# A change to a kernel

A Trainium2 kernel in raw Bass. Each change is traced through the code before it is run; then its result is given, and at the end why.

## The inputs

From the reference program:

~~~python
D_MODEL = 1024
BATCH = 1
SEQ = 256
DEPTH = 1
RET_HEADS = 4
RET_V_DIM = D_MODEL // 2 // RET_HEADS
RET_QK_DIM = RET_V_DIM // 2
RET_CHUNK = 128
ATT_HEAD_DIM = 64
ATT_HEADS = D_MODEL // 2 // ATT_HEAD_DIM
DILATED_CONFIGS = ((128, 1), (512, 4), (2048, 16))
N_EXPERTS = 16
EC_CAPACITY_FACTOR = 2
D_FF_EXPERT = 2048
RET_QK_W = RET_HEADS * RET_QK_DIM
RET_V_W = RET_HEADS * RET_V_DIM
ATT_W = ATT_HEADS * ATT_HEAD_DIM
MIX_WIDTH = RET_V_W + ATT_W
IN_PROJ_WIDTH = 2 * RET_QK_W + 2 * RET_V_W + 3 * ATT_W
RMS_EPS = 1e-6
GN_EPS = 1e-5
MASK_VALUE = -1e30
DEPTH_2 = 2
P_DIM = 256
D_FF = 2816
ML_HEADS = 4
ML_QK_DIM = 64
ML_V_DIM = 128
ML_CHUNK = 64
SW_Q_HEADS = 8
SW_KV_HEADS = 2
SW_HEAD_DIM = 64
WINDOW = 128
REL_BUCKETS = 32
REL_MAX_DIST = 128
EPS = 1e-6
ML_QK_W = ML_HEADS * ML_QK_DIM
ML_V_W = ML_HEADS * ML_V_DIM
SW_Q_W = SW_Q_HEADS * SW_HEAD_DIM
SW_KV_W = SW_KV_HEADS * SW_HEAD_DIM
_drawn_inputs = setup_inputs
def setup_inputs(seed=0):
    out = dict(first_inputs(seed))
    for name, value in second_inputs(seed + 1).items():
        if name != "x":
            out[name + "_2"] = value
    return out
def setup_inputs(seed=0):
    import zlib
    import numpy as np
    out = dict(_drawn_inputs(seed))
    spreads = {}
    factors = {'g_pre_mix': 3.146,
     'g_post_ffn': 8.0,
     'b_igate_2': 200.0,
     'ml_out_norm_2': 3.366,
     'q_norm_2': 8.0,
     'k_norm_2': 8.0,
     'sinks_2': 198.662,
     'ple_norm_2': 52.507,
     'rel_bias_2': 2.764,
     'ffn2_norm_2': 3.596}
    for name, (base, spread) in spreads.items():
        noise = np.random.default_rng([zlib.crc32(name.encode()), seed]).standard_normal(out[name].shape)
        drawn = base * np.exp(spread * noise) if base else spread * noise
        out[name] = __import__('jax').numpy.asarray(drawn.astype(out[name].dtype))
    for name, factor in factors.items():
        out[name] = (out[name] * factor).astype(out[name].dtype)
    return out
~~~

## The kernel

This version passes the check below. Parts that the changes do not touch are left out, as marked.

~~~python
import numpy as np
import concourse.bass as bass
from concourse import mybir
from contextlib import ExitStack
F32 = mybir.dt.float32
ROUNDED = mybir.dt.float32r
ALU = mybir.AluOpType
ACT = mybir.ActivationFunctionType
AX = mybir.AxisListType
P = 128
D = 1024
TOK = 256
NT = TOK // P
KT = D // P
# ... lines 15 to 17 left out
NE, CAP, FE = 16, 32, 2048
GROUP = 4
NQ = NE // GROUP
# ... lines 21 to 27 left out
SLOT = 2048
# ... lines 29 to 40 left out
POS_WOUT = _pos
POS_LAYER = POS_WOUT + 4
# ... lines 43 to 45 left out
FIRST_SLOT = [POS_IN[name, half] for name, _ in IN_PIECES for half in range(2)] + list(range(POS_WOUT, POS_LAYER))
OUT_ORDER = list(range(4, KT)) + list(range(4))
BIG = 8
BIG_SLOT = 2 * SLOT
EXPERT_SLOTS = 12
LATE_BANK = (0, 1, 6, 7)
GROUP_SLOTS = GROUP * EXPERT_SLOTS
MOE_SLOTS = NE * EXPERT_SLOTS
# ... lines 54 to 124 left out
class InOrder:
# ... lines 126 to 131 left out
    def wait_ge(self, signal, value):
        self.settle()
        self.program.wait_ge(signal, value)
    def run(self, instruction, *args, **kwargs):
        self.settle()
        self.open = True
        return instruction(*args, **kwargs)
    def loop(self, turns, first=0):
        self.settle()
        with self.program.Fori(first, turns) as i:
            yield i
            self.settle()
def build(nc, a, const, skew, mod_rows, out):
    ctx = ExitStack()
    with ctx:
        S = Signals(nc, ctx)
        def sb(name, shape):
            return ctx.enter_context(nc.sbuf_tensor(name, shape, F32))
        def sb_rounded(name, shape):
            return ctx.enter_context(nc.sbuf_tensor(name, shape, ROUNDED))
        ring = sb("ring", [P, R, SLOT])
# ... lines 153 to 158 left out
        early = nc.alloc_sbuf_tensor_at("early", [P, 4 * TOK], F32, offset=hid_at)
# ... lines 160 to 166 left out
        zeros = sb("zeros", [P, TOK])
# ... lines 168 to 183 left out
        onehot_rounded = nc.alloc_sbuf_tensor_at("onehot_rounded", [P, NT, NE, CAP], ROUNDED, offset=arena_at + 4 * ONEHOT_AT)
        PS = ctx.enter_context(nc.psum_tensor("PS", [P, 8, 512], F32))
        class Region:
            def __init__(self, at):
                self.at = at
            def take(self, *dims):
                n = int(np.prod(dims))
                v = arena[:, self.at:self.at + n]
                self.at += n
                assert self.at <= ARENA, self.at
                if len(dims) == 2:
                    v = v.rearrange("p (a b) -> p a b", a=dims[0])
                elif len(dims) == 3:
                    v = v.rearrange("p (a b c) -> p a b c", a=dims[0], b=dims[1])
                return v
        def con(name, a_=None):
            at, n = CONST_AT[name]
            v = cst[:, at:at + n]
            return v.rearrange("p (a b) -> p a b", a=a_) if a_ else v
        def p_(name):
            at, n = PAR_AT[name]
            return cur[:, at:at + n]
        ident = con("ident")
        def slot(pos, *dims):
            n = int(np.prod(dims))
            v = ring[:, pos % R, 0:n]
# ... lines 210 to 218 stand in the diff
            elif m < 7:
                v = moe_ring[:, m - 4, :]
            else:
                v = turned_and_rows
            return v.rearrange("p (a b) -> p a b", a=dims[0])
        first = Region(0)
        mod = first.take(6, D)
        moe_start = 5 * D
# ... lines 227 to 231 left out
        g_pre_rows = Region(first.at).take(P)[0:KT, :]
        bucket = Region(first.at + P).take(3 * P)
# ... lines 234 to 245 left out
        att_bias = early[:, 0:NT * TOK].rearrange("p (t n) -> p t n", t=NT)
        rep = early[0:SW_H, NT * TOK:NT * TOK + 3 * P]
# ... lines 248 to 253 left out
        router = Region(0)
        w_router = router.take(KT, NE)
        e_hT = router.take(4, P)
        gated_e = router.take(NT, 4 * CAP)
        GT_e = router.take(TOK)
        assert router.at == ONEHOT_AT
        onehot = router.take(NT, NE * CAP).rearrange("p t (e c) -> p t e c", e=NE)
        gated = router.take(NT, NE * CAP).rearrange("p t (e c) -> p t e c", e=NE)
        xe = router.take(KT, CAP)
        aff = router.take(NT, NE)
        place = router.take(NT, NE)
        rt_stat = router.take(3, NT)
        top8 = router.take(8)
        affT = router.take(TOK)
# ... lines 268 to 282 stand in the diff
        f_gu = ffn.take(2, TOK)
        lay = Region(0)
        gates = lay.take(8, TOK)
        gate_rows = lay.take(NT, 2 * ML_H)
        mqkT = lay.take(4, TOK)
        mva = lay.take(NT, ML_H, ML_DV + 1)
        mo = lay.take(NT, HALF)
# ... lines 290 to 299 left out
        a_split = nc.alloc_sbuf_tensor_at("a_split", [P, 2, ML_H, TOK], ROUNDED, offset=arena_at + 4 * lay.at)
# ... lines 301 to 314 left out
        def gate_up_weights(pos, c, part):
            return slot(pos + 3 * (c // 2) + part, KT, FFN_STEP)[:, :, (c % 2) * P:(c % 2 + 1) * P]
        def down_weights(pos, c):
            return slot(pos + 3 * (c // 2) + 2, 2, D)[:, c % 2, :]
        def unit(part, u, *dims):
            n = int(np.prod(dims)) if dims else UNIT
            v = units[:, part, u % UNIT_BUFFERS, 0:n]
            return v.rearrange("p (k n) -> p k n", k=dims[0]) if len(dims) == 2 else v
        def first_part(n):
            return slot(FIRST_SLOT[n // 2], SLOT)[:, (n % 2) * UNIT:(n % 2 + 1) * UNIT]
        def half_slot(u, width):
            n = 2 * width if width < D else D
            return slot(POS_LAYER + u // 2, 2 * n)[:, (u % 2) * n:(u % 2 + 1) * n], n
        block = ctx.enter_context(nc.Block())
        FILLS = LAYER_SLOTS // R
        @block.sync
        def _(sp):
            def fill(pos, src, before=0):
# ... lines 333 to 339 stand in the diff
                dst = slot(pos, *src.shape[1:])
                sp.dma_start(dst, src).then_inc(S[f"slot{pos % R}_full"], 16)
            w_ada = a["w_ada"][0].rearrange("(p k) n -> p k n", k=KT)
            w_in = a["w_in"][0].rearrange("(k p) n -> p k n", k=KT)
            w_out = a["w_out"][0].rearrange("(k p) n -> p k n", k=KT)
            def constant(name, dst, signal):
                at, n = CONST_AT[name]
                sp.dma_start(dst, const[0:dst.shape[0], at:at + n]).then_inc(S[signal], 16)
            def small_fills(name):
                if name == "ak":
                    constant("rel_pos", rel[:, 0, :], "rel_full")
                    constant("rel_neg", rel[:, 1, :], "rel_full")
                    constant("bucket", bucket[0:BUCKETS + 1, :], "relb_full")
                    sp.wait_ge(S["relb_masked"], 1)
                    sp.dma_start(relb[0:BUCKETS, :], a["rel_bias_2"]).then_inc(S["relb_full"], 16)
                    constant("dist", dist, "const_full")
                    constant("ln_count", ln_count, "const_full")
                elif name == "aq":
                    for g in range(4):
                        sp.dma_start(b_late[32 * g:32 * g + 32], a["b_ada"][0, ADA_WIDTH:3 * ADA_WIDTH].rearrange(
                            "(i g n) -> g i n", i=2, g=4)[g].partition_broadcast(32)).then_inc(S["late_full"], 16)
                    sp.dma_start(cst[:, P:NKEPT], const[:, P:NKEPT]).then_inc(S["const_full"], 16)
                elif name == "av":
                    for i, gain in enumerate(("g_post_mix", "g_pre_ffn", "g_post_ffn")):
                        sp.dma_start(wide[:, i + 1, :], a[gain][0].partition_broadcast(P)).then_inc(S["late_full"], 16)
# ... lines 365 to 369 left out
            for name, col in IN_PIECES:
                for half in range(2):
                    fill(POS_IN[name, half], w_in[:, 4 * half:4 * half + 4, col:col + 512])
                    for _ in range(ADA_AFTER.get((name, half), 0)):
                        ada_fill(i)
                        i += 1
                small_fills(name)
            for i in range(4):
                fill(POS_WOUT + i, w_out[:, OUT_ORDER[2 * i]:OUT_ORDER[2 * i] + 2, :])
# ... lines 379 to 406 stand in the diff
                    sp.dma_start(band, bass.AP(skew.tensor, P, [[3 * P - 1, P], [3 * P * P, SW_H], [1, TOK]])).then_inc(
                        S["band_full"], 16)
                    sp.dma_start(p_("ffn1"), a["ffn1_norm_2"][1 - l].rearrange("(p k) -> p k", k=KT)).then_inc(
                        S["gain_full"], 16)
                    for name in NORMS[1:]:
                        sp.dma_start(p_(name), a[{"mix": "mix_norm_2", "ple": "ple_norm_2"}.get(
                            name, name + "_norm_2")][l].rearrange("(p k) -> p k", k=KT)).then_inc(S["par_full"], 16)
                    for name, src in (("b_i", "b_igate_2"), ("b_f", "b_fgate_2")):
                        sp.dma_start(p_(name)[0:ML_H, :], a[src][l].rearrange("(h o) -> h o", o=1)).then_inc(
                            S["par_full"], 16)
                    sp.dma_start(p_("ml_gain"), a["ml_out_norm_2"][l].rearrange("h d -> (h d)").partition_broadcast(P)).then_inc(
                        S["par_full"], 16)
                    for name, src in (("q_gain", "q_norm_2"), ("k_gain", "k_norm_2"), ("sink", "sinks_2")):
                        sp.dma_start(p_(name), a[src][l].partition_broadcast(P)).then_inc(S["par_full"], 16)
                    sp.dma_start(w_ple, a["w_ple_2"][l].rearrange("(j p) n -> p j n", p=P)).then_inc(S["ple_full"], 16)
                    sp.dma_start(pT, a["p_2"][l, 0].rearrange("(j p) n -> p j n", p=P)).then_inc(S["ple_full"], 16)
                def ffn(pos, wi, wo, beside=None):
                    wi_l = a[wi][l].rearrange("(p k) n -> p k n", k=KT)
                    def step(i, at, before):
                        for part in range(2):
                            fill(at + part, wi_l[:, :, bass.ds(i * FFN_STEP + part * DFF, FFN_STEP)], before)
                        fill(at + 2, a[wo][l, bass.ds(i * FFN_STEP, FFN_STEP), :].rearrange(
                            "(u p) n -> p u n", u=2), before)
                    with sp.Fori(0, FFN_PAIRS) as b:
                        for i in range(2):
                            step(b * 2 + i, pos + 3 * i, l * LAYER_SLOTS + b * R)
                    if beside is not None:
                        beside()
                    step(FFN_STEPS - 1, pos + 3 * (FFN_STEPS - 1), l * LAYER_SLOTS)
                def rows_of(w, pos, k):
                    w_l = a[w][l].rearrange("(p k) n -> p k n", k=k)
                    for i in range(k // 2):
                        fill(pos + i, w_l[:, 2 * i:2 * i + 2, :], l * LAYER_SLOTS)
                ffn(POS_LAYER + OFF_FFN1, "ffn1_wi_2", "ffn1_wo_2", layer_constants)
                z = a["w_in_2"][l].rearrange("(p k) n -> p k n", k=KT)
                for j, (col, width) in enumerate(Z_PIECES):
                    for half in range(2):
                        fill(POS_LAYER + OFF_Z + 2 * j + half, z[:, 4 * half:4 * half + 4, col:col + width],
                             l * LAYER_SLOTS)
                rows_of("w_a_2", POS_LAYER + OFF_WA, 4)
                rows_of("w_b_2", POS_LAYER + OFF_WB, 4)
                rows_of("w_out_2", POS_LAYER + OFF_WO, KT)
                ffn(POS_LAYER + OFF_FFN2, "ffn2_wi_2", "ffn2_wo_2")
                rows_of("w_ple_gate_2", POS_LAYER + OFF_PLE, KT)
            sp.wait_ge(S["gain_full"], 16 * (LAYERS + 1))
            sp.wait_ge(S["x_layer"], NT * LAYERS + 1)
            sp.dma_start(out[0, 0:P, :], x[:, 0, :]).then_inc(S["stored"], 16)
            sp.wait_ge(S["x_half"], LAYERS)
            sp.dma_start(out[0, P:TOK, 0:512], x[:, 1, 0:512]).then_inc(S["stored"], 16)
            sp.wait_ge(S["x_layer"], NT * (LAYERS + 1))
            sp.dma_start(out[0, P:TOK, 512:D], x[:, 1, 512:D]).then_inc(S["stored"], 16)
            sp.wait_ge(S["stored"], 48)
        @block.gpsimd
        def _(pool):
            nc.gpsimd.memset(zeros[:, :], 0.0).then_inc(S["zeros"], 1)
# ... lines 462 to 468 left out
            nc.gpsimd.memset(spare[:, 2:3], 0.0).then_inc(S["big_used"], BIG)
            def inverse_root(need, turn, src, eps, signal):
                pool.wait_ge(S[need], turn)
                n = src.shape[1]
                nc.gpsimd.tensor_tensor(src, src, eps[:, 0:n], ALU.add)
                nc.gpsimd.drain()
                nc.gpsimd.tensor_tensor(src, src, halves[:, 0:n], ALU.pow).then_inc(S[signal], 1)
            def row_root(name, l=0, src=ms[:, :]):
                inverse_root("mean_squares", norm_turn(name, l), src, eps_rms, "row_roots")
# ... lines 478 to 513 left out
        def _(program):
# ... lines 515 to 527 left out
            def square_sum(src, t, into, unread, scale=1.0 / 32):
                activation(unread, src, ACT.Square, scale=scale, accum_out=into[:, t:t + 1]).then_inc(
# ... lines 530 to 532 left out
            def first_hi(*ns):
                for n in ns:
                    pos = FIRST_SLOT[n // 2]
                    if n % 2 == 0:
                        act.wait_ge(S[f"slot{pos % R}_full"], 16 * (pos // R + 1))
                    if n >= UNIT_BUFFERS:
                        act.wait_ge(S["unit_used"], n - UNIT_BUFFERS + 1)
                    activation(unit(0, n), first_part(n), ACT.Copy).then_inc(S["unit_hi"], 1)
# ... lines 541 to 546 left out
            activation(hn[:, 0, :], x[:, 0, :], ACT.Copy, scale=ms[:, 0:1]).then_inc(S["xn"], 1)
# ... lines 548 to 566 left out
            activation(akT.rearrange("p a n -> p (a n)"), two_banks(4), ACT.Copy).then_inc(S["cols_copied"], 1)
            act.wait_ge(S["rep"], 1)
            activation(rep, PS[0:SW_H, 6, 0:3 * P], ACT.Copy).then_inc(S["rep_copied"], 1)
# ... lines 570 to 577 left out
            def att_copy(h):
# ... lines 579 to 581 left out
                activation(scores[:, 2 + h % 2, :], PS[:, 6, :], ACT.Copy).then_inc(S["att_pT"], 1)
# ... lines 583 to 590 left out
            activation(qkT.rearrange("p a n -> p (a n)"), two_banks(0), ACT.Copy).then_inc(S["cols_copied"], 1)
            att_exp(2)
            att_exp(3)
            for h in range(2, ATT_H, 2):
# ... lines 595 to 597 left out
                elif h == 6:
# ... lines 599 to 605 left out
            def y_hi(bank, k):
                activation(hT_split[:, 0, k:k + 2, :].rearrange("p k n -> p (k n)"), PS[:, bank, :], ACT.Copy).then_inc(
# ... lines 608 to 610 left out
            for turn, (bank, k) in enumerate(((0, 4), (1, 6), (4, 0), (5, 2))):
                act.wait_ge(S["first_T"], 3 + turn)
                y_hi(bank, k)
# ... lines 614 to 617 left out
            for t in range(NT):
                act.wait_ge(S["mixed"], t + 1)
                square_sum(two_banks(2 * t), t, ms_post, unread(t))
                if t == 1:
                    act.wait_ge(S["first_T"], 7)
                    activation(hT[:, :, 0:P], two_banks(4).rearrange("p (k n) -> p k n", k=KT), ACT.Copy).then_inc(
# ... lines 624 to 626 left out
            activation(hn_split[:, 0, 0, :], hn[:, 0, :], ACT.Copy).then_inc(S["hn_hi"], 1)
            act.wait_ge(S["first_T"], 8)
            activation(hT[:, 0:4, P:TOK], PS[:, 6, :].rearrange("p (k n) -> p k n", k=4), ACT.Copy).then_inc(
                S["first_hT"], 1)
            activation(hn_split[:, 0, 1, :], hn[:, 1, :], ACT.Copy).then_inc(S["hn_hi"], 1)
            act.wait_ge(S["logits"], 1)
            act.wait_ge(S["logits_max"], 1)
            for t in range(NT):
                last = activation(aff[:, t, :], PS[:, 0, NE * t:NE * t + NE], ACT.Exp,
                                    bias=rt_stat[:, 0, t:t + 1], accum_out=rt_stat[:, 1, t:t + 1])
# ... lines 637 to 653 stand in the diff
                    act.wait_ge(S["big_used"], before + KT // 2)
# ... lines 655 to 662 stand in the diff
            for t, (signal, turn) in enumerate((("combined_first", 1), ("combined", 1))):
                act.wait_ge(S[signal], turn)
                square_sum(two_banks(6 * t), t, ms_post, arena[:, 6 * D:7 * D])
            def split_hi(u, weights, slot_pos, first_use, base, fills):
                if u >= UNIT_BUFFERS or base > FIRST_UNITS:
                    act.wait_ge(S["unit_used"], base + (u - UNIT_BUFFERS + 1))
                if first_use:
                    act.wait_ge(S[f"slot{slot_pos % R}_full"], fills + 16 * (slot_pos // R + 1))
                activation(unit(0, u, *weights.shape[1:]), weights, ACT.Copy).then_inc(S["unit_hi"], 1)
            def halves_hi(us, width, base, fills):
                for u in us:
                    split_hi(u, half_slot(u, width)[0], POS_LAYER + u // 2, u % 2 == 0, base, fills)
            def gate_up_hi(off, c, base, fills):
                for part in range(2):
                    split_hi(2 * off + gate_unit(c) + part, gate_up_weights(POS_LAYER + off, c, part),
                             POS_LAYER + off + 3 * (c // 2) + part, c % 2 == 0, base, fills)
            def down_hi(off, c, base, fills):
                split_hi(2 * off + down_unit(c), down_weights(POS_LAYER + off, c),
                         POS_LAYER + off + 3 * (c // 2) + 2, c % 2 == 0, base, fills)
# ... lines 682 to 689 left out
            def norm_T_hi(name, l):
                for k in range(KT):
# ... lines 692 to 695 left out
                    activation(hT_split[:, 0, k, :], PS[:, turned_bank(name, k), (k // 4) * TOK:(k // 4) * TOK + TOK],
                               ACT.Copy, scale=1.0 if name == "mixed" else p_(name)[:, k:k + 1]).then_inc(S["hT_hi"], 1)
            def ffn_tanh(off, hidden, base, fills):
                def sub(c, hidden, base, fills):
                    act.wait_ge(S["f_gate"], hidden + (c + 1))
                    activation(f_tanh[:, c % 2, :], f_act[:, c % 2, :], ACT.Tanh, scale=0.5).then_inc(S["f_tanh"], 1)
                    if c + 2 < FFN_SUBS:
                        gate_up_hi(off, c + 2, base, fills)
                    if c + 1 < FFN_SUBS:
                        down_hi(off, c + 1, base, fills)
                down_hi(off, 0, base, fills)
                for b in act.loop(FFN_PAIRS):
                    for c in range(4):
                        sub(c, hidden + b * 4, base + b * 12, fills + b * 16)
                for c in range(4 * FFN_PAIRS, FFN_SUBS):
                    sub(c, hidden, base, fills)
            for l in range(LAYERS):
# ... lines 713 to 728 left out
                activation(up_first, two_banks(2), ACT.Copy).then_inc(S["up_copied"], 1)
# ... lines 730 to 733 left out
                for t in range(NT):
                    last = activation(gate_rows[:, t, :], PS[:, 4 + t, 0:2 * ML_H], ACT.Copy, scale=ms[:, t:t + 1])
                last.then_inc(S["z_copied"], 1)
                for t in range(NT):
                    last = activation(sq[:, t, 0:384], PS[:, 4 + t, 2 * ML_H:2 * ML_H + 384], ACT.Copy,
# ... lines 739 to 754 left out
                activation(sqT.rearrange("p a n -> p (a n)"), two_banks(6), ACT.Copy).then_inc(S["sqT"], 1)
# ... lines 756 to 765 left out
                def sw_copy(h):
# ... lines 767 to 769 left out
                    activation(sw_pT[:, h % 2, :], PS[:, h % 2, 0:3 * P], ACT.Copy).then_inc(S["sw_pT"], 1)
# ... lines 771 to 814 left out
                activation(a_split[:, 0, :, :].rearrange("p k n -> p (k n)"), two_banks(4), ACT.Copy).then_inc(
# ... lines 816 to 824 left out
                activation(hT_split[:, 0, 0:4, :].rearrange("p k n -> p (k n)"), two_banks(0), ACT.Copy).then_inc(
# ... lines 826 to 849 left out
        def _(program):
# ... lines 851 to 967 left out
            def y_lo(turn, bank, k):
                dve.wait_ge(S["h_rows"], KT + turn)
                tt(hT_split[:, 1, k:k + 2, :].rearrange("p k n -> p (k n)"), PS[:, bank, :],
# ... lines 971 to 986 left out
            for t in range(NT):
# ... lines 988 to 992 left out
                dve.wait_ge(S["row_roots"], norm_turn(f"moe{t}"))
                stt(hn[:, t, :], hn[:, t, :], ms[:, t:t + 1], mod[:, 3, :], ALU.mult, ALU.add).then_inc(S["h_moe"], 1)
            def add_normed(gate, signal, apart):
                for t in range(NT):
# ... lines 997 to 1000 left out
                    last.then_inc(S[signal], 1)
# ... lines 1002 to 1010 left out
            dve.run(V.tensor_reduce, rt_stat[:, 0, :], PS[:, 0, 0:NT * NE].rearrange("p (t e) -> p t e", t=NT), AX.X, ALU.max,
# ... lines 1012 to 1014 left out
            tt(aff, aff, wide_of(rt_stat[:, 2, :], NE), ALU.mult).then_inc(S["selected"], 1)
            dve.wait_ge(S["select_T"], 1)
            for i in range(CAP // 8):
                left = PS[0:NE, 1, 0:TOK] if i == 0 else affT[0:NE, :]
                dve.run(V.max, top8[0:NE, :], left)
                dve.run(V.match_replace, affT[0:NE, :], top8[0:NE, :], left, -1.0)
            ts(chosen[0:NE, :], affT[0:NE, :], -1.0, None, ALU.is_equal)
            dve.run(V.tensor_tensor_scan, count[0:NE, :], chosen[0:NE, :], zeros[0:NE, :], 0.0, ALU.add, ALU.add)
            tt(affT[0:NE, :], count[0:NE, :], chosen[0:NE, :], ALU.mult).then_inc(S["selected"], 1)
            dve.wait_ge(S["select_T"], 2)
            for first, last_e in ((0, GROUP), (GROUP, NE)):
                for t in range(NT):
                    last = tt(onehot_rounded[:, t, first:last_e, :],
                              con("cap_iota").unsqueeze(1).to_broadcast([P, last_e - first, CAP]),
                              wide_of(PS[:, 2, t * NE + first:t * NE + last_e], CAP), ALU.is_equal)
                last.then_inc(S["selected"], 1)
            dve.wait_ge(S["gathered"], 2)
            dve.run(V.tensor_copy, group_rows[:, 512:D], PS[:, 7, :]).then_inc(S["xeT"], 1)
            for half in range(2):
                dve.wait_ge(S["gathered"], 2 + half + 1)
                last = dve.run(V.tensor_copy, xe[:, 4 * half:4 * half + 4, :],
                               PS[:, 6 + half, :].rearrange("p (k n) -> p k n", k=4)[:, :, 0:CAP])
            last.then_inc(S["xe"], 1)
# ... lines 1038 to 1047 stand in the diff
                    if r > 0 or not isinstance(q, int):
                        dve.wait_ge(S["xe_free"], e + 1)
                        dve.run(V.tensor_copy, xe, xeT[:, :, bass.ds(e * CAP, CAP)]).then_inc(S["xe"], 1)
                    dve.run(V.tensor_copy, gated_e.rearrange("p t (g c) -> p t g c", g=4),
                            gated[:, :, bass.ds(e, 1), :].to_broadcast([P, NT, 4, CAP])).then_inc(S["GT"], 1)
                    dve.wait_ge(S["e_tanh"], e + 1)
# ... lines 1054 to 1061 stand in the diff
            add_normed(gate_f, "x_layer", 6)
            def row_of_roots(name, turn):
                dve.wait_ge(S["root_row"], turn)
                dve.run(V.tensor_copy, root_row, PS[:, ROOT_BANK[name], 0:TOK])
            def norm_T_rest(name, l, parts=range(KT)):
                for k in parts:
                    dve.wait_ge(S["hT_hi"], KT * split_turn(name, l) + (k + 1))
                    stt(hT_split[:, 1, k, :], PS[:, turned_bank(name, k), (k // 4) * TOK:(k // 4) * TOK + TOK],
                        1.0 if name == "mixed" else p_(name)[:, k:k + 1],
                        hT_split[:, 0, k, :].bitcast(F32), ALU.mult, ALU.subtract).then_inc(S["hT"], 1)
            def split_rest(u, weights, base):
                dve.wait_ge(S["unit_hi"], base + (u + 1))
                dims = weights.shape[1:]
                tt(unit(1, u, *dims), weights, unit(0, u, *dims).bitcast(F32), ALU.subtract).then_inc(
# ... lines 1076 to 1079 left out
            def gate_up_rest(off, c, base):
                for part in range(2):
                    split_rest(2 * off + gate_unit(c) + part, gate_up_weights(POS_LAYER + off, c, part), base)
            def down_rest(off, c, base):
                split_rest(2 * off + down_unit(c), down_weights(POS_LAYER + off, c), base)
# ... lines 1085 to 1120 left out
            def add_rows(name, scale, signal, l, off, between=None):
                bank = 0 if name == "mixed" else 4
                for t in range(NT):
# ... lines 1124 to 1129 left out
                    stt(x[:, t, :], PS[:, bank + 2 * t:bank + 2 * t + 2, :].rearrange("p b n -> p (b n)"), scale(t),
                        x[:, t, :], ALU.mult, ALU.add).then_inc(S[signal], 1)
            by_root = lambda t: ms_scaled[:, t:t + 1]
            for l in range(LAYERS):
# ... lines 1134 to 1343 left out
                for n in range(2):
                    dve.wait_ge(S["ple_up"], 2 * NT * l + 3 + n)
                    part = slice(512 * n, 512 * n + 512)
                    stt(ga[:, 1, part], ga[:, 1, part], 1.0, PS[:, 2 + n, :], ALU.add, ALU.mult)
                    stt(x[:, 1, part], ga[:, 1, part], 0.5, x[:, 1, part], ALU.mult, ALU.add).then_inc(
                        S["x_layer" if n else "x_half"], 1)
        @block.tensor
        def _(pe):
            mm = nc.tensor.matmul
            def full(pos, fills=0):
                pe.wait_ge(S[f"slot{pos % R}_full"], fills + 16 * (pos // R + 1))
# ... lines 1355 to 1447 left out
            pe.wait_ge(S["relb_full"], 32)
            mm(PS[0:SW_H, 6, 0:3 * P], relb[:, :], bucket[0:BUCKETS + 1, :], start=True, stop=True).then_inc(S["rep"], 1)
# ... lines 1450 to 1544 left out
            def out_rows(t, ks):
                for k in ks:
# ... lines 1547 to 1549 left out
                    for half in range(2):
                        first_, last = split_mm(PS[:, 2 * t + half, :], h_rows(k, t),
                                                [unit(i, n)[:, 512 * half:512 * half + 512] for i in range(2)],
                                                start=(k == 4), stop=(k == 3))
                        if t + half == 0 and n % 2 == 1:
# ... lines 1555 to 1576 left out
            def logits(t):
                pe.wait_ge(S["first_hT"], KT + 5 + 2 * t)
                for k in range(KT):
                    last = mm(PS[:, 0, t * NE:(t + 1) * NE], hT_tile(k, t), w_router[:, k, :], start=(k == 0),
# ... lines 1581 to 1583 left out
            pe.wait_ge(S["router_full"], 16)
# ... lines 1585 to 1589 left out
            for t in range(NT):
                last = nc.tensor.transpose(PS[0:NE, 1, t * P:(t + 1) * P], aff[:, t, :], ident)
            last.then_inc(S["select_T"], 1)
            pe.wait_ge(S["selected"], 2)
            for t in range(NT):
                last = nc.tensor.transpose(PS[:, 2, t * NE:(t + 1) * NE], affT[0:NE, t * P:(t + 1) * P],
                                           ident[0:NE, 0:NE])
# ... lines 1597 to 1599 left out
            def gather(out, k, first, last_e):
                for t in range(NT):
                    for i in range(2):
                        last = mm(out, hn_split[:, i, t, k:D:KT],
# ... lines 1604 to 1606 left out
            for half in range(2):
                for t in range(NT):
                    for i in range(2):
                        last = mm(PS[:, 6 + half, :], onehot_rounded[:, t, 0:GROUP, :].rearrange("p e c -> p (e c)"),
                                  hn_split[:, i, t, 512 * half:512 * half + 512], start=(t + i == 0), stop=(t + i == NT))
                last.then_inc(S["gathered"], 1)
            pe.wait_ge(S["xeT"], 2)
            for k in range(KT):
                last = nc.tensor.transpose(PS[:, 6 + k // 4, (k % 4) * P:(k % 4 + 1) * P], group_rows[:, k:D:KT], ident)
                if k % 4 == 3:
                    last.then_inc(S["gathered"], 1)
            def gather_rest():
                pe.wait_ge(S["selected"], 4)
                pe.wait_ge(S["xeT"], 3)
                for k in range(KT):
                    if k == 4:
                        pe.wait_ge(S["xeT"], 3 + 4)
                    gather(PS[:, LATE_BANK[k % 4], 0:NE * CAP - P], k, GROUP, NE).then_inc(S["gathered"], 1)
                pe.wait_ge(S["xeT"], 3 + KT)
                for bank in LATE_BANK:
                    mm(PS[:, bank, 0:2], zeros[0:1, 0:P], zeros[0:1, 0:2], start=True, stop=False, skip_group_check=True)
            def combine(e, signals=(None, None)):
                pe.wait_ge(S["GT_group"], e + 1)
                pe.wait_ge(S["y_copied"], e + 1)
                for turn in range(2):
                    if turn == 1:
                        last.then_inc(S["gathered"], 1)
                        pe.wait_ge(S["gathered"], 4 + KT + 2 * e + 2)
                    for t in range(NT):
                        for n in range(2):
                            g = 2 * n + (t + turn) % 2
                            rows = slice(32 * g, 32 * g + 32)
                            last = mm(PS[:, 6 * t + n, TOK * (g % 2):TOK * (g % 2) + TOK], GT_e[rows, t * P:(t + 1) * P],
                                      Y_e[rows, :], start=False, stop=False, skip_group_check=True,
                                      tile_position=(32 * g, 0))
                        if turn == 1 and signals[t] is not None:
                            last.then_inc(S[signals[t]], 1)
            def experts(q):
# ... lines 1645 to 1651 stand in the diff
                    for part in range(2):
                        for i in range(KT // 2):
                            at = r * EXPERT_SLOTS + part * (KT // 2) + i
                            arrived(at)
                            for kk in range(2):
# ... lines 1657 to 1668 stand in the diff
                        last = nc.tensor.transpose(PS[:, 5, TOK + t * P:TOK + (t + 1) * P], gated_e[:, t, :], ident)
                    last.then_inc(S["gathered"], 1)
                    pe.wait_ge(S["e_hid"], e + 1)
                    for s in range(4):
                        last = nc.tensor.transpose(PS[:, 4, s * P:(s + 1) * P], e_hid[:, s:512:4], ident)
                        if s == 0:
                            last.then_inc(S["xe_free"], 1)
                    last.then_inc(S["e_tr"], 1)
                    pe.wait_ge(S["e_hT"], e + 1)
                    pe.wait_ge(S["GT_group"], e + 1)
                    for j in range(4):
                        at = r * EXPERT_SLOTS + KT + j
                        arrived(at)
# ... lines 1682 to 1691 stand in the diff
            combine(NE - 1, ("combined_first", "combined"))
            for l in range(LAYERS):
                layer_fills = l * (LAYER_SLOTS // R * 16)
                def split_mm(out, lhs, rhs, start, stop, **flags):
                    passes = [mm(out, lhs[i], rhs[j], start=start and i + j == 0, stop=stop and i == 1, **flags)
                              for i, j in ((0, 0), (0, 1), (1, 0))]
                    return passes[0], passes[-1]
                def take(u):
                    pe.wait_ge(S["unit_split"], FIRST_UNITS + l * LAYER_UNITS + (u + 1))
                def halves_product(us, first_k, n_k, width, outs, turn=None, by_bank=1):
                    per_unit = half_slot(0, width)[1] // width
                    for n, u in enumerate(us):
                        take(u)
                        for kk in range(per_unit):
                            k = first_k + n * per_unit + kk
                            if turn is not None:
                                pe.wait_ge(S["hT"], KT * turn + (k + 1))
                            w = [unit(i, u, per_unit, width)[:, kk, :] for i in range(2)]
                            for m, (out_, lhs, rhs) in enumerate(outs(w, k)):
                                flags = {} if by_bank == 1 else {"skip_group_check": True}
                                first, last = split_mm(out_, lhs, rhs, start=(k == 0 and m % by_bank == 0),
                                                       stop=(k == n_k - 1), **flags)
                                if u % 2 == 1 and kk + m == 0:
# ... lines 1715 to 1723 left out
                def tile_rows(us, ks, t, n_k, bank, lhs, turn=None):
                    for k, u in zip(ks, us):
# ... lines 1726 to 1729 left out
                        for n in range(2):
                            first, last = split_mm(PS[:, bank + n, :], lhs(k, t),
# ... lines 1732 to 1738 left out
                def rows_by_tile(off, turn, bank):
                    rows_split(off, KT, bank, turn=turn, last_k=4)
                    us = stage_units(off, 4, 4, KT)
                    tile_rows(us, range(4, KT), 0, KT, bank, hT_rows, turn).then_inc(S["rows_done"], 1)
                    tile_rows(us, range(4, KT), 1, KT, bank + 2, hT_rows)
                def ffn(off, hidden, base, turn, name):
                    def first_up(base, turn):
                        pe.wait_ge(S["unit_split"], base + 2 * off + 2)
                        for k in range(KT):
                            pe.wait_ge(S["hT"], KT * turn + (k + 1))
                            for part in range(2):
                                _, last = split_mm(PS[:, 0, part * TOK:(part + 1) * TOK],
                                                   [unit(i, 2 * off + part, KT, P)[:, k, :] for i in range(2)],
                                                   [hT_split[:, i, k, :] for i in range(2)],
                                                   start=(k + part == 0), stop=(k == KT - 1), skip_group_check=True)
                                if k == KT - 1:
                                    last.then_inc(S["unit_used"], 1)
                    def up(c, base):
                        for part in range(2):
                            n = 2 * off + gate_unit(c) + part
                            pe.wait_ge(S["unit_split"], base + (n + 1))
                            for k in range(KT):
                                w = [unit(i, n, KT, P)[:, k, :] for i in range(2)]
                                if c in SPLIT_SUBS:
                                    first, last = split_mm(PS[:, 2 * (c % 2), part * TOK:(part + 1) * TOK], w,
                                                           [hT_split[:, i, k, :] for i in range(2)],
                                                           start=(k == 0), stop=(k == KT - 1))
                                else:
                                    bank = 2 * (c % 2) + part
                                    first = mm(PS[:, bank, :].rearrange("p (i n) -> p i n", i=2), w[0], hT_split[:, :, k, :],
# ... lines 1769 to 1792 left out
                    for b in range(4):
                        mm(PS[:, 4 + b, 0:2], zeros[0:1, 0:P], zeros[0:1, 0:2], start=True, stop=False,
                           skip_group_check=True)
# ... lines 1796 to 1877 left out
                def sw_av(h):
# ... lines 1879 to 1883 left out
                    mm(PS[:, 7, h * DH:(h + 1) * DH], sw_pT[:, h % 2, P:TOK], v(1), start=False, stop=True).then_inc(
# ... lines 1885 to 2029 left out
~~~

## The check

Each version is built for the chip and then run in the instruction-level simulator with its race detector on. The run must end, and the outputs must be finite and agree with the reference within bounds. A version can fail by a data race, a semaphore race, a deadlock, NaN or inf, wrong values, a read of memory that it has not written, or a refusal by the build. The simulator fills memory that was never written with NaN and refuses most reads of bytes that still belong to an earlier tile.

## Change 1, to the kernel above

~~~diff
--- before.py
+++ after.py
@@ -210,9 +210,13 @@
             return v.rearrange("p (a b) -> p a b", a=dims[0]) if len(dims) == 2 else v
         def ring_pair(m):
             return (POS_LAYER + 2 * m) % R
-        def big(i, *dims):
-            m = i % BIG
-            if m < 3:
+        def big_buffer(i, peeled):
+            return i if peeled and i < BIG else (i - 1) % BIG
+        def big(i, *dims, peeled=False):
+            m = big_buffer(i, peeled)
+            if peeled and i == BIG:
+                v = xeT.rearrange("p k n -> p (k n)")
+            elif m < 3:
                 v = ring[:, ring_pair(m):ring_pair(m) + 2, :].rearrange("p a n -> p (a n)")
             elif m == 3:
                 v = wide.rearrange("p a n -> p (a n)")
@@ -268,15 +272,14 @@
         chosen = router.take(TOK)
         count = router.take(TOK)
         e_act = router.take(512)
+        Y_e = router.take(TOK)
         assert router.at <= 5 * D
         gate_f = mod[:, 5, :]
-        e_tanh = onehot[:, 0, :, :].rearrange("p e c -> p (e c)")
-        e_hid = onehot[:, 1, :, :].rearrange("p e c -> p (e c)")
+        e_tanh, e_hid = early[:, 0:512], early[:, 512:2 * 512]
         group_rows = gated.rearrange("p t e c -> p (t e c)")
         moe = Region(6 * D)
         xeT = moe.take(KT, NE * CAP)
         assert moe.at == HN_SPLIT_AT
-        Y_e = moe.take(TOK)
         ffn = Region(0)
         f_tanh = ffn.take(2, TOK)
         f_act = ffn.take(2, TOK)
@@ -333,7 +336,7 @@
                 if pos >= R:
                     sp.wait_ge(S["slot_used"], before + (pos - R + 1))
                 if POS_LAYER <= pos < POS_LAYER + R:
-                    sp.wait_ge(S["big_used"], BIG + MOE_SLOTS - 7 + (pos - POS_LAYER) // 2)
+                    sp.wait_ge(S["big_used"], BIG + MOE_SLOTS - 6 + (pos - POS_LAYER) // 2)
                 n = 1
                 for s in src.shape[1:]:
                     n *= s
@@ -379,28 +382,42 @@
             sp.wait_ge(S["ret_y"], 1)
             sp.dma_start(w_router, a["w_router"][0].rearrange("(p k) e -> p k e", k=KT)).then_inc(S["router_full"], 16)
             sp.wait_ge(S["mod_full"], 32)
-            def big_fill(i, src, before):
-                if i < 3:
+            def big_fill(i, src, before, peeled):
+                signal = S[f"big{big_buffer(i, peeled)}_full"]
+                if peeled and i < 3:
                     sp.wait_ge(S["slot_used"], POS_LAYER - R + 2 * i + 2)
-                elif i == 3:
+                elif peeled and i == 3:
                     sp.wait_ge(S["x_mid"], 1)
-                elif i == 4:
+                elif peeled and i == 4:
                     sp.wait_ge(S["mixed"], NT)
-                elif i == 7:
+                elif peeled and i == 7:
                     sp.wait_ge(S["logits"], 1)
                     sp.wait_ge(S["hn_split"], 1)
-                sp.wait_ge(S["big_used"], before + (i + 1))
-                sp.dma_start(big(i, *src.shape[1:]), src).then_inc(S[f"big{i % BIG}_full"], 16)
-            with sp.Fori(0, NQ) as q:
+                elif peeled and i == BIG:
+                    signal = S["router_full"]
+                elif peeled and i <= 2 * BIG:
+                    sp.wait_ge(S["big_used"], i)
+                else:
+                    sp.wait_ge(S["big_used"], before + (i + 1))
+                sp.dma_start(big(i, *src.shape[1:], peeled=peeled), src).then_inc(signal, 16)
+            def group_fills(q, peeled):
                 for r in range(GROUP):
                     at = r * EXPERT_SLOTS
                     for part, w in enumerate(("w_gate_e", "w_up_e")):
                         rows = a[w][0, q * GROUP + r].rearrange("(p k) n -> p k n", k=KT)
                         for i in range(KT // 2):
-                            big_fill(at + part * (KT // 2) + i, rows[:, 2 * i:2 * i + 2, :], q * GROUP_SLOTS)
+                            if not (peeled and at + part * (KT // 2) + i == BIG - 1):
+                                big_fill(at + part * (KT // 2) + i, rows[:, 2 * i:2 * i + 2, :], q * GROUP_SLOTS, peeled)
+                            else:
+                                held = rows[:, 2 * i:2 * i + 2, :]
                     rows = a["w_down_e"][0, q * GROUP + r].rearrange("(j p s) n -> p j s n", j=4, s=4)
                     for j in range(4):
-                        big_fill(at + KT + j, rows[:, j, :, :], q * GROUP_SLOTS)
+                        big_fill(at + KT + j, rows[:, j, :, :], q * GROUP_SLOTS, peeled)
+                        if peeled and at + KT + j == BIG:
+                            big_fill(BIG - 1, held, 0, peeled)
+            group_fills(0, True)
+            with sp.Fori(1, NQ) as q:
+                group_fills(q, False)
             for l in range(LAYERS):
                 def layer_constants():
                     sp.wait_ge(S["skew_written"], 32)
@@ -637,17 +654,8 @@
             last.then_inc(S["aff_exp"], 1)
             act.wait_ge(S["gathered"], 1)
             activation(group_rows[:, 0:512], PS[:, 6, :], ACT.Copy).then_inc(S["xeT"], 1)
-            act.wait_ge(S["xe"], 1)
-            for half in range(2):
-                last = activation(xeT[:, 4 * half:4 * half + 4, 0:P], PS[:, 6 + half, :].rearrange("p (k n) -> p k n", k=4),
-                                  ACT.Copy)
-            last.then_inc(S["xeT"], 1)
             program.dma_start(p_("ffn1"), a["ffn1_norm_2"][0].rearrange("(p k) -> p k", k=KT)).then_inc(
                 S["gain_full"], 16)
-            for k in range(0, KT, 2):
-                act.wait_ge(S["gathered"], 4 + k + 1)
-                activation(xeT[:, k, P:NE * CAP], PS[:, LATE_BANK[k % 4], 0:NE * CAP - P], ACT.Copy).then_inc(S["xeT"], 1)
-            act.wait_ge(S["gathered"], 4 + KT)
             def hidden_rows(q):
                 for r in range(GROUP):
                     before = BIG + q * GROUP_SLOTS + r * EXPERT_SLOTS
@@ -655,8 +663,21 @@
                     activation(e_tanh, PS[:, 2, :], ACT.Tanh, scale=0.5).then_inc(S["e_tanh"], 1)
                     act.wait_ge(S["e_tr"], q * GROUP + r + 1)
                     activation(e_hT.rearrange("p s n -> p (s n)"), PS[:, 4, :], ACT.Copy).then_inc(S["e_hT"], 1)
+                    if r == 0 and isinstance(q, int):
+                        act.wait_ge(S["big_used"], before + KT + 1)
+                        act.wait_ge(S["xe"], 1)
+                        for half in range(2):
+                            last = activation(xeT[:, 4 * half:4 * half + 4, 0:P],
+                                              PS[:, 6 + half, :].rearrange("p (k n) -> p k n", k=4), ACT.Copy)
+                        last.then_inc(S["xeT"], 1)
                     act.wait_ge(S["big_used"], before + EXPERT_SLOTS)
                     activation(Y_e, PS[:, 5, 0:TOK], ACT.Copy).then_inc(S["y_copied"], 1)
+                    if r == 0 and isinstance(q, int):
+                        for k in range(0, KT, 2):
+                            act.wait_ge(S["gathered"], 5 + k + 1)
+                            activation(xeT[:, k, P:NE * CAP], PS[:, LATE_BANK[k % 4], 0:NE * CAP - P],
+                                       ACT.Copy).then_inc(S["xeT"], 1)
+                        act.wait_ge(S["gathered"], 5 + KT)
             hidden_rows(0)
             for q in act.loop(NQ, 1):
                 hidden_rows(q)
@@ -1038,10 +1059,6 @@
             for t in range(NT):
                 last = tt(gated[:, t, :, :], onehot_rounded[:, t, :, :].bitcast(F32), wide_of(aff[:, t, :], CAP), ALU.mult)
             last.then_inc(S["selected"], 1)
-            for k in range(1, KT, 2):
-                dve.wait_ge(S["gathered"], 4 + k + 1)
-                dve.run(V.tensor_copy, xeT[:, k, P:NE * CAP], PS[:, LATE_BANK[k % 4], 0:NE * CAP - P]).then_inc(S["xeT"], 1)
-            dve.wait_ge(S["xeT"], 3 + KT)
             def hidden_rows(q):
                 for r in range(GROUP):
                     e = q * GROUP + r
@@ -1054,8 +1071,18 @@
                     stt(e_act, e_tanh, 1.0, PS[:, 2, :], ALU.add, ALU.mult)
                     dve.wait_ge(S["big_used"], BIG + q * GROUP_SLOTS + r * EXPERT_SLOTS + KT)
                     stt(e_hid, e_act, 0.5, PS[:, 3, :], ALU.mult, ALU.mult).then_inc(S["e_hid"], 1)
-                    dve.wait_ge(S["gathered"], 4 + KT + 2 * e + 1)
+                    if r == 0 and isinstance(q, int):
+                        dve.wait_ge(S["gathered"], 4 + 1)
+                    else:
+                        dve.wait_ge(S["gathered"], 4 + KT + 2 * e + 1)
                     dve.run(V.tensor_copy, GT_e, PS[:, 5, TOK:2 * TOK]).then_inc(S["GT_group"], 1)
+                    if r == 0 and isinstance(q, int):
+                        for k in range(1, KT, 2):
+                            dve.wait_ge(S["gathered"], 5 + k + 1)
+                            dve.wait_ge(S["big_used"], BIG + KT + 1)
+                            dve.run(V.tensor_copy, xeT[:, k, P:NE * CAP],
+                                    PS[:, LATE_BANK[k % 4], 0:NE * CAP - P]).then_inc(S["xeT"], 1)
+                        dve.wait_ge(S["xeT"], 3 + KT)
             hidden_rows(0)
             for q in dve.loop(NQ, 1):
                 hidden_rows(q)
@@ -1645,7 +1672,12 @@
                 fills = q * (GROUP_SLOTS // BIG * 16)
                 alone = isinstance(q, int)
                 def arrived(i):
-                    pe.wait_ge(S[f"big{i % BIG}_full"], fills + 16 * (i // BIG + 1))
+                    if alone and i == BIG:
+                        pe.wait_ge(S["router_full"], 32)
+                    elif alone and i < BIG:
+                        pe.wait_ge(S[f"big{i}_full"], 16)
+                    else:
+                        pe.wait_ge(S[f"big{big_buffer(i, alone)}_full"], fills + 16 * ((i - 1) // BIG + 1))
                 for r in range(GROUP):
                     e = q * GROUP + r
                     pe.wait_ge(S["xe"], e + 1)
@@ -1657,12 +1689,10 @@
                                 k = 2 * i + kk
                                 for g in range(4):
                                     last = mm(PS[32 * g:32 * g + 32, 2 + part, :], xe[:, k, :],
-                                              big(at, 2, SLOT)[:, kk, 512 * g:512 * g + 512],
+                                              big(at, 2, SLOT, peeled=alone)[:, kk, 512 * g:512 * g + 512],
                                               start=(k == 0), stop=(k == KT - 1), tile_position=(0, 32 * g))
                             last.then_inc(S["big_used"], 1)
-                    if alone and r == 0:
-                        gather_rest()
-                    else:
+                    if not alone or r > 0:
                         combine(e - 1)
                     pe.wait_ge(S["GT"], e + 1)
                     for t in range(NT):
@@ -1682,10 +1712,12 @@
                         for s in range(4):
                             for g in range(4):
                                 last = mm(PS[32 * g:32 * g + 32, 5, 0:256], e_hT[:, s, 32 * j:32 * j + 32],
-                                          big(at, 4, D)[:, s, 256 * g:256 * g + 256],
+                                          big(at, 4, D, peeled=alone)[:, s, 256 * g:256 * g + 256],
                                           start=(j == 0 and s == 0), stop=(j == 3 and s == 3),
                                           tile_position=(0, 32 * g))
                         last.then_inc(S["big_used"], 1)
+                    if alone and r == 0:
+                        gather_rest()
             experts(0)
             with pe.Fori(1, NQ) as q:
                 experts(q)
~~~

### Trace

**Step 1. Inventory.**
- `big`/`big_buffer`: group 0 maps i<8 to buffer i, i=8 to the bytes of `xeT`, and later i to (i-1)%8.
- Router region: `Y_e` moves in after `e_act`. `e_tanh` and `e_hid` move to `early`.
- `fill`: the constant -7 becomes -6.
- `big_fill`/`group_fills`: group 0 is peeled, fill 8 signals `router_full`, and fill 7 is issued after fill 8.
- ACT, DVE: the `xeT` copies move into expert 0, and `gathered` targets shift by one.
- PE: `arrived` is remapped, `gather_rest()` moves after expert 0's down products.

**Step 2. Buffer reuse.** `big_used` starts at 8 (the memset adds BIG). Fill 9 goes to buffer 0, last used by product 0, and waits for 9 = 8+1. Fill 16 goes to buffer 7 and waits for 16 = 8+8. Fill 17 goes to buffer 0, held by fill 9, and needs 8+10 = 18; `before + (i + 1)` gives 18. For q=1, i=0 the buffer is 7, held by fill 40, needing 49; before=48 gives 49. The mapping holds.

**Step 3. Arrival counts.** Group 0, i=9: buffer 0, 16*(8//8+1)=32, its second fill. i=47: buffer 6, fills 6, 15, 23, 31, 39, 47 make six, and 16*(46//8+1)=96. For q=1, i=0: (-1)//8+1=0, so the target is 96 on buffer 7; its fills 7, 16, 24, 32, 40 and this one make six. For q=1, i=1: 112 on buffer 0, its seventh. These are exact.

**Step 4. Layer hand-over.** 192 products end at `big_used`=200. Buffer 0's last product is 185, needing 8+186=194, and the line gives 8+192-6+0=194. Buffers 1 and 2 give 195 and 196. Closed.

**Step 5. Space of `Y_e`.** Widths: 128+512+256+256=1152; two of 1024 give 3200; 256, 32, 32, 6, 8, 256, 256, 256, 512 give 4814; `Y_e` gives 5070, under 5120. The old place at `HN_SPLIT_AT` would have overwritten `hn_split`, which the late gather still reads; the move clears that.

**Step 6. `e_tanh` and `e_hid`.** `early` is 4*256=1024 floats and the two views use 512 each. `onehot_rounded` therefore survives expert 0 for `gather_rest`. Each half is written before its reader: `e_tanh` signals DVE, and `e_hid` signals the transposes. What else lives at `hid_at` during the experts is left out.

**Step 7. `gathered` and a possible deadlock.** The counts are 2 from the row gathers and 4 after the transposes; expert 0's GT transposes make 5. DVE waits `4 + 1`. `gather_rest` makes 6 to 13; ACT waits `5 + k + 1` and at last 13; DVE's odd k match. In r=1, `combine(0)` increments to 14 and waits 4+8+0+2=14. The GT transposes make 15, and DVE waits 4+8+2+1=15.

Does PE wait on ACT while ACT waits on PE? ACT's first `xeT` copy needs `big_used` at 8+9=17, which is down product j=0, issued by PE without any `xeT` wait inside expert 0. It also needs `xe`>=1, given by DVE before. ACT then copies `Y_e` at 20. PE then enters `gather_rest`, where `xeT`>=3 is met, and k=4 waits for 7, met by two ACT and two DVE copies. The end at 11 is reached by eight copies. No cycle appears.

**Step 8. PSUM in the late gather.** Banks 6 and 7 are read by ACT before `xeT` reaches 3, and PE writes them only after `pe.wait_ge(S["xeT"], 3)`. DVE's copy into `xe` finished before `xe` let PE go. In expert 0, banks 0 and 1 are touched from the late gather on; the bit-clearing products follow `xeT`=11. `combine(0)` comes after, in r=1. Ordered.

**Step 9. Overwriting weights in `xeT`.** Product 8 is the only reader of fill 8. ACT waits `before + KT + 1`=17 and DVE waits `BIG + KT + 1`=17, which is that product's completion. Closed.

**Step 10. `router_full`, used twice.** The router weights signal it first: `sp.dma_start(w_router, ...).then_inc(S["router_full"], 16)`. PE waits `pe.wait_ge(S["router_full"], 16)` before the logits, and `arrived(8)` waits 32. Can fill 8's increments come while the 16-wait is still pending?

SP's path to fill 8: `mod_full`, `slot_used` for fills 0 to 2, `x_mid`, and `mixed`>=NT for fill 4. Fills 5 and 6 add nothing. Fill 7 is held back: `if not (peeled and at + part * (KT // 2) + i == BIG - 1)`. Only fill 7 waits on `logits`, and it follows fill 8. Fill 8's own branch is only `signal = S["router_full"]`. None of these waits is on `router_full`.

Could `mixed` imply PE had passed its 16-wait? ACT square-sums the output-product banks after `mixed`, and those come from `out_rows`, printed before the wait. `logits` needs `first_hT`, whose copy ACT makes only after `mixed` reaches 2. So `mixed` precedes the logits; nothing printed puts the router wait ahead of it. Some calls are left out.

So the `w_router` transfer and fill 8 may both be in flight on one semaphore. The Trainium skill's page on DMA says that a DMA's engines post their +1 independently, that same-queue DMAs do not complete in order, and that two in flight on one semaphore let a wait be met by the later one's increments. For instance 10 from `w_router` and 6 from fill 8 satisfy 16, with part of `w_router` not landed.

**Step 11. Was it safe before the reorder?** Had fill 7 stayed ahead, `sp.wait_ge(S["logits"], 1)` would stand before fill 8, and the logits follow the 16-wait. The reorder removes exactly this edge.

**Step 12. Earlier tenants of `xeT`.** Fill 8 now writes arena 6D to 10D soon after `mixed`. ACT's junk output `unread(t)` and the first part's arrays are left out, so their overlap cannot be judged.

**Step 13. Weighing.** Counts, reuse, late gather and space hold. The remaining fault is the `router_full` wait for 16, which increments of two unordered DMAs can meet. The forecast is a semaphore race. A data race on unseen tenants of `xeT` ranks second.

Verdict before the run: it fails with a semaphore race (chance of passing: 22 in 100).

### Result

The version failed with a semaphore race.

~~~text
SemaphoreRace: PE (I-7043) waits for semaphore $113 router_full >= 16, which can be met by SP (I-149) (incremented it to 16) and also by SP (I-165) (incremented it to 32): on hardware the wait may pass after either.
~~~

## Trying a fix

Step 10 found it: $113 is `router_full`, PE (I-7043) its 16-wait, very likely the one before the logits; the increments to 16 and 32 match `w_router` (I-149) and fill 8 (I-165). SP must hold fill 8 until the first transfer has landed; fill 7 stays behind it.

~~~diff
--- before.py
+++ after.py
@@ -395,4 +395,5 @@
                     sp.wait_ge(S["hn_split"], 1)
                 elif peeled and i == BIG:
+                    sp.wait_ge(S["router_full"], 16)
                     signal = S["router_full"]
                 elif peeled and i <= 2 * BIG:
~~~

Fill 8's increments now follow the full 16 of `w_router`, the ones PE's wait counts, so that wait has one meaning; 32 still needs both. `w_router` was issued earlier and needs nothing from fill 8, so SP cannot deadlock here. No count or space changes. The open risk is a data race with an earlier tenant of `xeT` or of `early`, whose uses are partly left out; it keeps the odds below certainty. Chance of passing: 73 in 100.

The patched version failed with a data race.

~~~text
PsumBankConflict: PSUM bank conflict (core 0): PE WRITE(PS) and the earlier PE WRITE(PS) both use PSUM bank 1, partitions 0-31, and nothing orders them: the earlier instruction is PE instruction #986 and engine PE is only synchronized with PE instructions through #984. PSUM collision: two Tensor Engine matmuls from different row tiles (stationary operands at SBUF partitions 0 and 64, tiling mode 32x128) write the same PSUM bank quadrant (partitions 0-127 and 0-127) without ordering. The PE array runs different row tiles of one tiling mode concurrently; on trn2 this is NRT error 1004 (PSUM_COLLISION) at 4 or more fp32 columns per matmul and silently wrong sums at 1-2 columns. Order the two with a semaphore wait, or put them on different banks. (neuron-cc's scheduler fences such pairs, in a pass concourse does not run; Tile serializes the accesses to each PSUM bank.)
[cut]
~~~

### A second try, on top of the first

The first try stands: the semaphore race is gone, and a fault it hid now shows; the message's tail is cut. The bit-clearing products of `gather_rest` read `zeros[0:1, 0:P]`, row tile 0, and write banks 0, 1, 6 and 7. `combine(0)` writes bank 1 with g = 2, stationary rows at partition 64. Before the change, expert 0's GT transposes and `GT_group` >= 1 stood between them. The moved `gather_rest()` now follows both, so `combine(0)`'s waits on `GT_group` and `y_copied` are met by earlier work; #986 is very likely the bank 1 clearing product. Queue order does not separate row tiles. The last clearing product must signal and `combine` must wait for it, which covers banks 6 and 7 too. Using `gathered` makes it 14 and moves later targets by one.

~~~diff
--- before.py
+++ after.py
@@ -1076,5 +1076,5 @@
                         dve.wait_ge(S["gathered"], 4 + 1)
                     else:
-                        dve.wait_ge(S["gathered"], 4 + KT + 2 * e + 1)
+                        dve.wait_ge(S["gathered"], 5 + KT + 2 * e + 1)
                     dve.run(V.tensor_copy, GT_e, PS[:, 5, TOK:2 * TOK]).then_inc(S["GT_group"], 1)
                     if r == 0 and isinstance(q, int):
@@ -1653,12 +1653,15 @@
                 pe.wait_ge(S["xeT"], 3 + KT)
                 for bank in LATE_BANK:
-                    mm(PS[:, bank, 0:2], zeros[0:1, 0:P], zeros[0:1, 0:2], start=True, stop=False, skip_group_check=True)
+                    last = mm(PS[:, bank, 0:2], zeros[0:1, 0:P], zeros[0:1, 0:2], start=True, stop=False,
+                              skip_group_check=True)
+                last.then_inc(S["gathered"], 1)
             def combine(e, signals=(None, None)):
                 pe.wait_ge(S["GT_group"], e + 1)
                 pe.wait_ge(S["y_copied"], e + 1)
+                pe.wait_ge(S["gathered"], 5 + KT + 2 * e + 1)
                 for turn in range(2):
                     if turn == 1:
                         last.then_inc(S["gathered"], 1)
-                        pe.wait_ge(S["gathered"], 4 + KT + 2 * e + 2)
+                        pe.wait_ge(S["gathered"], 5 + KT + 2 * e + 2)
                     for t in range(NT):
                         for n in range(2):
~~~

The clearing products end at `gathered` = 14, and `combine(0)` waits for 14 before its first write. Its first turn makes 15, waited as 5+8+0+2; expert 1's GT transposes make 16, DVE's 5+8+2+1. For later experts the new wait names GT transposes already consumed, so nothing can deadlock. ACT's last 13 is unchanged. A left-out use of `gathered` after the experts, or a race on unseen tenants of `early` or `xeT`, remains possible. Chance of passing: 80 in 100.

The patched version passed the check.

The passing run confirms that the patches cure both reported faults; the patched version was not run on a chip. The new `gathered` wait orders row tiles that need it and leaves the late gather after expert 0's down products. The first patch gives up the overlap of `w_router` and fill 8: SP holds fill 8, and the fills behind it, until the router weights have landed. Naming the PE wait and #986 rested partly on left-out lines.

## Why change 1 failed

The first rule, from the Trainium skill's page on DMA: two DMAs in flight on one semaphore can mix their per-engine increments. A later DMA's increment that the wait does not count is safe only when it is ordered after the wait, or after the increments which that wait counted. Before the change `router_full` had one printed DMA. Had fill 8 kept its place behind fill 7, the `logits` wait would have protected it. On a chip PE could read router weights that had not landed if both transfers overlap; not run.

The second rule, from the message and the Trainium skill's page on PSUM: TensorE products from different row tiles of one tiling mode may not write one bank and quadrant at the same time, and software has to order them. PE's queue order is not enough. Before the change, expert 0's GT transposes came after the clearing products, and the `GT_group` wait in `combine(0)` therefore covered them.

The trace in hindsight. The forecast was right for the first run. Step 10 decided it, with the 16-wait that 10 plus 6 increments can meet and SP's path to fill 8 free of any `router_full` or `logits` wait; step 11 named the missing `logits` edge.

Step 8 is too strong where it ends in "Ordered". It places `combine(0)` in r=1, after the bit-clearing products, but no wait or explicit drain that covers those products stood between the two. The first message did not report this gap; the run of the first try did. Step 13 repeats the error: it counts the late gather among the parts that hold and calls the `router_full` wait the remaining fault, although the clearing products were a second one. Step 7's 13 for the late gather holds, and its 14 and 15 are right for the failing version; in the patched version the clearing products make 14, and the later two become 15 and 16.

The counts of steps 2 to 4 recompute: 18 for fill 17, 96 for slot 47, 194 for the hand-over. Step 5 gives 5070.

Step 12's doubt about `xeT`'s earlier tenants rested on left-out lines. The patched version still puts fill 8 there and met no race in the simulator. Step 6 left `early`'s other tenants open for the same reason, and they raised nothing either.

To carry over. When a change adds a second DMA to an existing semaphore, check that every wait for the earlier, smaller value is passed, or the first DMA's full count awaited, before the new DMA is issued, by following the issuing queue's waits; moving a fill can remove the one that ensured it. When a change moves TensorE products past a wait, check also that products of other row tiles of the same tiling mode that write the same bank and quadrant are still separated from the moved ones by a wait or an explicit drain that covers whichever come first.
